# A change to a kernel

A Trainium2 kernel in Tile. Each change is traced through the code before it is run; then its result is given, and at the end why.

## The inputs

From the reference program:

~~~python
D_MODEL = 2048
BATCH = 1
SEQ = 256
DEPTH = 1
GRID_W = 64
WIN_H = 8
WIN_W = 16
Q_BLOCK = 128
HEAD_DIM = 128
NA_WIDTH = D_MODEL // 2
NA_HEADS = NA_WIDTH // HEAD_DIM
SSM_WIDTH = D_MODEL // 4
SSM_CH = 16
SSM_GROUPS = SSM_WIDTH // SSM_CH
SSM_STATE = 64
MEM_WIDTH = D_MODEL // 4
MEM_HEADS = 4
MEM_HEAD_DIM = MEM_WIDTH // MEM_HEADS
N_MEM = 256
MIX_WIDTH = NA_WIDTH + SSM_WIDTH + MEM_WIDTH
IN_WIDTH = 3 * NA_WIDTH + SSM_WIDTH + MEM_WIDTH
D_FF = 4 * D_MODEL
EPS = 1e-6
DT_MIN = 1e-3
DT_MAX = 1e-1
LAM_RE_MAX = -1e-4
kernel_name = "hybrid_natten_s5_memory_block"
_first_inputs = setup_inputs
_narrow_inputs = setup_inputs
~~~

The reference program's inputs, by name, type and shape:

~~~text
x: float32 [1, 256, 2048]
mem: float32 [1, 256, 2048]
norm_mix_pre: float32 [1, 2048]
w_in: float32 [1, 2048, 4096]
na_rpb: float32 [1, 8, 15, 31]
ssm_lam_re: float32 [1, 2, 32, 64]
ssm_lam_im: float32 [1, 2, 32, 64]
ssm_log_dt: float32 [1, 2, 32]
ssm_b_re: float32 [1, 2, 32, 64, 16]
ssm_b_im: float32 [1, 2, 32, 64, 16]
ssm_c_re: float32 [1, 2, 32, 16, 64]
ssm_c_im: float32 [1, 2, 32, 16, 64]
ssm_d: float32 [1, 32, 16]
w_glu: float32 [1, 512, 512]
b_glu: float32 [1, 512]
mem_norm: float32 [1, 2048]
w_mem_kv: float32 [1, 2048, 1024]
out_norm_na: float32 [1, 1024]
out_norm_ssm: float32 [1, 512]
out_norm_mem: float32 [1, 512]
w_out: float32 [1, 2048, 2048]
norm_mix_post: float32 [1, 2048]
norm_mlp_pre: float32 [1, 2048]
w_ff1: float32 [1, 2048, 8192]
w_ff2: float32 [1, 8192, 2048]
norm_mlp_post: float32 [1, 2048]
~~~

## The kernel

This version passes the check below.

~~~python
import math
from contextlib import ExitStack
import numpy as np
import concourse.bass as bass
import concourse.tile as tile
from concourse import mybir
from concourse._compat import with_exitstack
from concourse.masks import make_identity
F32 = mybir.dt.float32
F32R = mybir.dt.float32r
I32 = mybir.dt.int32
AF = mybir.ActivationFunctionType
ALU = mybir.AluOpType
AX = mybir.AxisListType
PSUM = bass.MemoryType.PSUM
S = 256
D = 2048
KT = D // 128
DFF = 4 * D
GRID_W = 64
WIN_H = 8
WIN_W = 16
NAH = 8
MEMH = 4
EPS = 1e-6
LAM_RE_MAX = -1e-4
SCALE = 128 ** -0.5
MASKED = -3.0e38
CH = 8
G1 = 14
HALF = DFF // 2 // 128
GLU_AT = 4
V_PRE, V_MEM, V_NA, V_SSM, V_MO, V_POST, V_MLP, V_BGLU, V_D, NV = 0, 16, 32, 40, 44, 48, 64, 80, 84, 88
def plan():
    p = []
    def k_outer(m, cols, rows=KT):
        for k in range(rows):
            p.extend((m, k, c) for c in cols)
    def out_outer(m, cols, ks):
        for c in cols:
            p.extend((m, k, c) for k in ks)
    k_outer("w_in", list(range(24, 28)) + list(range(28, 32)))
    k_outer("w_mem_kv", range(8), KT - 2)
    for cols in (range(4), range(4, 8)):
        for k in range(KT - 2, KT):
            p.extend(("w_mem_kv", k, c) for c in cols)
    for g in range(2):
        k_outer("w_in", range(16 + 4 * g, 20 + 4 * g))
        for h in range(4 * g, 4 * g + 4):
            out_outer("w_in", (h, 8 + h), range(KT))
    out_outer("w_out", range(16), range(12, 16))
    for o in range(0, 16, 2):
        if o == 2 * GLU_AT:
            out_outer("w_glu", range(4), range(4))
        out_outer("w_out", (o, o + 1), range(8))
    out_outer("w_out", range(16), range(8, 12))
    for h in range(2):
        b = HALF * h
        if h == 0:
            k_outer("w_ff1", range(b, b + G1))
            out_outer("w_ff1", range(b + G1, b + HALF), range(KT))
        else:
            out_outer("w_ff1", range(b, b + HALF), range(KT))
        for o in range(4):
            for k in range(b, b + HALF):
                p.extend(("w_ff2", k, c) for c in range(4 * o, 4 * o + 4))
    assert len(p) % CH == 0
    return p
def stream(mats):
    p = plan()
    out = np.empty((len(p) // CH, 128, CH, 128), np.float32)
    flat = {n: w.reshape(w.shape[0] // 128, 128, w.shape[1] // 128, 128) for n, w in mats.items()}
    for i, (m, k, c) in enumerate(p):
        out[i // CH, :, i % CH, :] = flat[m][k, :, c, :]
    return out.reshape(len(p) // CH, 128, CH * 128)
@with_exitstack
def hybrid_kernel(ctx: ExitStack, tc: tile.TileContext, A: dict, out: bass.AP, dbg=None):
    nc = tc.nc
    ctx.enter_context(tc.manual_schedule())
    mult, add, sub = ALU.mult, ALU.add, ALU.subtract
    clk = dict(V=0.0, G=0.0, A=0.0, E=0.0)
    chain = [None, 0.0]
    def book(e, cost):
        t = max(clk[e], clk["E"])
        if chain[0] is not None and chain[0] != e:
            t = max(t, chain[1])
        clk[e] = t + cost
        if chain[0] is not None:
            chain[:] = [e, t + cost + 200.0]
    class Engine:
        def __init__(self, e, raw):
            self.e, self.raw = e, raw
        def __getattr__(self, name):
            f = getattr(self.raw, name)
            e = self.e
            def call(o, *a, **kw):
                n = 1
                for d in o.shape[1:]:
                    n *= d
                if e == "E":
                    m = a[0].shape[-1]
                    if name == "transpose":
                        c = 110.0
                    elif a[0].dtype == F32R:
                        c = n * 0.4225
                    else:
                        c = max(n, 128) * 1.69 * (0.31 if m == 32 else 1.0) if n > 4 else 110.0
                elif name == "tensor_reduce":
                    c = 80 + 1.04 * a[0].shape[1] * a[0].shape[2]
                elif e == "A":
                    c = 175 + 0.76 * n
                elif e == "V":
                    c = (130 if n > 64 else 200) + n * {"tensor_copy": 0.52, "reciprocal": 8.0, "tensor_tensor_scan": 1.1,
                                   "tensor_scalar": 0.7, "memset": 0.3}.get(name, 1.04)
                else:
                    c = 150 + n * {"tensor_scalar": 1.1, "memset": 0.5, "tensor_copy": 1.6}.get(name, 2.25)
                book(e, c)
                return f(o, *a, **kw)
            return call
    V, G, ACT, PE = (Engine(e, r) for e, r in zip("VGAE", (nc.vector, nc.gpsimd, nc.scalar, nc.tensor)))
    const = ctx.enter_context(tc.tile_pool(name="const", bufs=1))
    wpool = ctx.enter_context(tc.tile_pool(name="wpool", bufs=3))
    small = ctx.enter_context(tc.tile_pool(name="small", bufs=4))
    ps = ctx.enter_context(tc.tile_pool(name="ps", bufs=1, space=PSUM))
    def acc():
        return ps.tile([128, 512], F32, name="acc", tag="bank", bufs=6)
    def att():
        return ps.tile([128, 512], F32, name="att", tag="bank", bufs=6)
    def big():
        return ps.tile([128, 1024], F32, name="big", tag="big", bufs=1)
    def tt(eng, o, a, b, op):
        eng.tensor_tensor(o, a, b, op=op)
    def stt(o, a, s, b, op0, op1):
        V.scalar_tensor_tensor(o, a, s, b, op0=op0, op1=op1)
    def ts(o, a, s1, op0, s2=None, op1=None, eng=None):
        if op1 is None:
            (eng or V).tensor_scalar(o, a, s1, None, op0=op0)
        else:
            (eng or V).tensor_scalar(o, a, s1, s2, op0=op0, op1=op1)
    def act(o, i, f=AF.Copy, **kw):
        ACT.activation(o, i, f, **kw)
    def split(h, l, src, g):
        act(h, src, AF.Copy, scale=g)
        stt(l, src, g, h.bitcast(F32), mult, sub)
    BD = const.tile([128, 2, 128], F32, name="BD")
    V.memset(BD, 0.0)
    dummy = small.tile([128, 2], F32, name="dummy", bufs=1)
    act(dummy, BD[:, 0, 0:2], AF.Exp)
    vecs = const.tile([128, NV], F32, name="vecs")
    nc.sync.dma_start(vecs, A["vecs"])
    lam = const.tile([128, 3, 32], F32, name="lam")
    nc.scalar.dma_start(lam, A["lam"])
    def keep_warm(p, n):
        for _ in range(n):
            PE.matmul(p[:, 0:128], BD[:, 0, :], BD[:, 1, :], start=True, stop=True, skip_group_check=True)
    keep_warm(acc(), 18)
    ident = const.tile([128, 128], F32, name="ident")
    make_identity(nc, ident)
    ones = const.tile([128, 2], F32, name="ones")
    G.memset(ones, 1.0)
    mhalf = const.tile([128, 2], F32, name="mhalf")
    G.memset(mhalf, -0.5)
    def col(base, i=0):
        return vecs[:, base + i:base + i + 1]
    tasks = []
    BACK = dict(V=2600.0, G=3000.0, A=2200.0)
    def spawn(gen, pri=1):
        i = sum(1 for t in tasks if t[0] <= pri)
        tasks.insert(i, [pri, gen, clk["E"]])
        return gen
    def live(gen):
        return any(t[1] is gen for t in tasks)
    def step(t):
        chain[:] = ["", clk["E"]]
        try:
            next(t[1])
            t[2] = chain[1]
        except StopIteration:
            tasks[:] = [u for u in tasks if u is not t]
        chain[0] = None
    def tick():
        for t in list(tasks):
            if any(clk[e] - clk["E"] > BACK[e] for e in BACK):
                break
            if t[2] <= clk["E"]:
                step(t)
    def drain(g):
        while live(g):
            for t in list(tasks):
                step(t)
    def wait_for(g):
        while live(g):
            yield
    wsrc = A["w"]
    NCHUNK = wsrc.shape[0]
    AHEAD, PREF = 2, 3
    before_dma, before_conv = {}, {}
    pool_share = [False]
    on_pool = {}
    class W:
        raw = {}
        con = {}
        cur, pos = -1, CH
        nd = nv = 0
    def w_dma(upto):
        while W.nd <= min(upto, NCHUNK - 1):
            c = W.nd
            for f in before_dma.pop(c, ()):
                f()
            W.raw[c] = wpool.tile([128, CH * 128], F32, name="wraw", tag="wraw", bufs=3)
            nc.sync.dma_start(W.raw[c], wsrc[c])
            W.nd += 1
    def w_conv(upto):
        while W.nv <= min(upto, NCHUNK - 1):
            c = W.nv
            w_dma(c)
            for f in before_conv.pop(c, ()):
                f()
            h = wpool.tile([128, CH * 128], F32R, name="wh", tag="wh", bufs=3)
            l = wpool.tile([128, CH * 128], F32R, name="wl", tag="wl", bufs=3)
            r = W.raw.pop(c)
            n = CH * 128
            cuts = [0, 256, n] if c == 0 else [0, n]
            back = {e: clk[e] - clk["E"] for e in "VG"}
            on_pool[c] = False
            for a, b in zip(cuts, cuts[1:]):
                act(h[:, a:b], r[:, a:b])
                tt(G if on_pool[c] else V, l[:, a:b], r[:, a:b], h[:, a:b].bitcast(F32), sub)
            W.con[c] = (h, l)
            W.nv += 1
            w_dma(c + PREF)
    def take(n):
        if W.pos == CH:
            if W.cur >= 0:
                del W.con[W.cur]
            W.cur += 1
            W.pos = 0
            w_conv(W.cur + AHEAD)
            if W.cur > 0:
                tick()
        elif W.pos == CH // 2:
            tick()
        h, l = W.con[W.cur]
        a, b = W.pos * 128, (W.pos + n) * 128
        W.pos += n
        return h[:, a:b], l[:, a:b]
    def mm3(o, wh, wl, xh, xl, start, stop):
        PE.matmul(o, wh, xh, start=start, stop=False, skip_group_check=True)
        PE.matmul(o, wh, xl, start=False, stop=False, skip_group_check=True)
        PE.matmul(o, wl, xh, start=False, stop=stop, skip_group_check=True)
    def mm_tok(o, fh, fl, wh, wl, start, stop):
        PE.matmul(o, fh, wh, start=start, stop=False, skip_group_check=True)
        PE.matmul(o, fh, wl, start=False, stop=False, skip_group_check=True)
        PE.matmul(o, fl, wh, start=False, stop=stop, skip_group_check=True)
    def rms(srcs, inv, name, bank=att, bcast=True, root=None, copy=True):
        p = bank()
        for t in range(2):
            for i, s in enumerate(srcs):
                PE.matmul(p[:, t:t + 1], s[:, t * 128:(t + 1) * 128], ones[:, 0:1], start=(i == 0),
                          stop=(i == len(srcs) - 1), skip_group_check=True)
        v = small.tile([128, 2], F32, name="rv", tag="rv")
        ts(v, p[:, 0:2], inv, mult, EPS, add)
        r = const.tile([128, 2], F32, name="rs_" + name)
        (root or rsqrt)(r, v)
        yield
        if not bcast:
            return r, None
        p = bank()
        for t in range(2):
            PE.matmul(p[:, 256 + t * 128:256 + (t + 1) * 128], r[:, t:t + 1].to_broadcast([128, 128]), ident,
                      start=True, stop=True, skip_group_check=True)
        if not copy:
            return r, p[:, 256:512]
        b = const.tile([128, 256], F32, name="rb_" + name, tag="rb", bufs=3)
        act(b, p[:, 256:512])
        yield
        return r, b
    def run(g):
        while True:
            try:
                next(g)
            except StopIteration as e:
                return e.value
    def rsqrt(r, v):
        h = small.tile([128, 2], I32, name="rh", tag="rh")
        y = small.tile([128, 2], F32, name="ry", tag="ry")
        t = small.tile([128, 2], F32, name="rt", tag="rt")
        ts(h, v.bitcast(I32), 1, ALU.logical_shift_right)
        ts(y.bitcast(I32), h, -1.0, mult, 1597463007.0, add)
        ts(v, v, 0.5, mult)
        for i in range(3):
            tt(V, t, y, y, mult)
            stt(t, t, 1.0 if i < 2 else -1.0, v, mult, mult)
            stt(r if i == 2 else y, t, -1.5 if i < 2 else 1.5, y, add, mult)
    def rsqrt_pool(r, v):
        y = small.tile([128, 2], F32, name="ry", tag="ry")
        t = small.tile([128, 2], F32, name="rt", tag="rt")
        tt(G, y, v, mhalf, ALU.pow)
        tt(V, t, y, y, mult)
        stt(t, t, -0.5, v, mult, mult)
        stt(r, t, 1.5, y, add, mult)
    A1 = ExitStack()
    A2 = ExitStack()
    a1 = A1.enter_context(tc.tile_pool(name="a1", bufs=1, side="left"))
    a2 = A2.enter_context(tc.tile_pool(name="a2", bufs=1, side="right"))
    xH = a1.tile([128, KT, 256], F32R, name="xH", tag="x16", bufs=2)
    xL = a1.tile([128, KT, 256], F32R, name="xL", tag="x16", bufs=2)
    xst, mst = {}, {}
    sums = {}
    def stage_in(store, src, k0, k1):
        q = k0 // 4
        if q not in store:
            store[q] = a1.tile([128, 4, 256], F32, name="xst", tag="xst", bufs=2)
        nc.sync.dma_start(store[q][:, k0 - 4 * q:k1 - 4 * q, :], src[:, k0:k1, :])
    def sumsq(name, src, eng=None, **kw):
        if name not in sums:
            sums[name] = a1.tile([128, 256], F32, name="sum_" + name, tag="sums", bufs=2)
            act(sums[name], src, AF.Square, **kw)
            return
        q = a1.tile([128, 256], F32, name="sq", tag="sq", bufs=2)
        act(q, src, AF.Square, **kw)
        tt(G, sums[name], sums[name], q, add)
    def x_prep(k):
        src = xst[k // 4][:, k % 4, :]
        split(xH[:, k, :], xL[:, k, :], src, col(V_PRE, k))
        sumsq("x", src)
    memS = {}
    def m_prep(k):
        src = mst[k // 4][:, k % 4, :]
        m = a1.tile([128, 2, 256], F32R, name="memS", tag="asb", bufs=4)
        memS[k] = m
        split(m[:, 0, :], m[:, 1, :], src, col(V_MEM, k))
        sumsq("m", src)
    for k0, k1 in ((0, 1), (1, 2), (2, 4), (4, 8), (8, 12), (12, 16)):
        before_dma.setdefault(k0, []).append(lambda k0=k0, k1=k1: stage_in(xst, A["xT"], k0, k1))
    for k0 in range(0, 16, 4):
        before_dma.setdefault(14 + k0, []).append(lambda k0=k0: stage_in(mst, A["memT"], k0, k0 + 4))
    for k in range(KT):
        before_conv.setdefault(k, []).append(lambda k=k: x_prep(k))
        before_conv.setdefault(16 + k, []).append(lambda k=k: m_prep(k))
    n32 = [0]
    def t32(name):
        return const.tile([128, 32], F32, name=name)
    lr, th, r2, lbr, lbi, cfr, cfi = (t32(n) for n in ("lr", "th", "r2", "lbr", "lbi", "cfr", "cfi"))
    pw = const.tile([128, 7, 2, 32], F32, name="pw")
    def s32(name):
        return small.tile([128, 32], F32, name=name, tag=name, bufs=1)
    def exp32(o, x):
        t, n, r, p = s32("et"), s32("en"), s32("er"), s32("ep")
        ni = small.tile([128, 32], I32, name="eni", tag="eni", bufs=1)
        ts(t, x, -87.0, ALU.max, 88.0, ALU.min)
        ts(n, t, 1.4426950408889634, mult, 12582912.0, add)
        ts(n, n, -12582912.0, add)
        stt(r, n, -0.693359375, t, mult, add)
        stt(r, n, 2.12194440054690583e-4, r, mult, add)
        ts(p, r, 1.0 / 5040, mult)
        for c in (1.0 / 720, 1.0 / 120, 1.0 / 24, 1.0 / 6, 0.5, 1.0):
            stt(p, p, c, r, add, mult)
        ts(n, n, 127.0, add, 8388608.0, mult)
        V.tensor_copy(ni, n)
        stt(o, p, 1.0, ni.bitcast(F32), add, mult)
    def lam_task():
        LR, LI, LD = lam[:, 0, :], lam[:, 1, :], lam[:, 2, :]
        dt, mag = s32("dt"), s32("mag")
        exp32(dt, LD)
        yield
        ts(lr, LR, LAM_RE_MAX, ALU.min)
        tt(V, mag, lr, dt, mult)
        exp32(mag, mag)
        yield
        tt(V, th, LI, dt, mult)
        k, r, y, sn, cs = s32("k"), s32("r"), s32("y"), s32("sn"), s32("cs")
        ts(k, th, 2 / math.pi, mult, 12582912.0, add)
        ts(k, k, -12582912.0, add)
        stt(r, k, -1.5703125, th, mult, add)
        stt(r, k, -4.837512969970703125e-4, r, mult, add)
        stt(r, k, -(math.pi / 2 - 1.5703125 - 4.837512969970703125e-4), r, mult, add)
        tt(V, y, r, r, mult)
        sc = [(-1.0) ** i / math.factorial(2 * i + 1) for i in range(6)]
        cc = [(-1.0) ** i / math.factorial(2 * i) for i in range(7)]
        ts(sn, y, sc[5], mult)
        for i in range(4, 0, -1):
            stt(sn, sn, sc[i], y, add, mult)
        tt(V, sn, sn, r, mult)
        tt(V, sn, sn, r, add)
        ts(cs, y, cc[6], mult)
        for i in range(5, 0, -1):
            stt(cs, cs, cc[i], y, add, mult)
        ts(cs, cs, 1.0, add)
        yield
        q, c, s, t = s32("q"), s32("c"), s32("s"), s32("t")
        ts(q, k, 0.25, mult, 12582912.0, add)
        ts(q, q, -12582912.0, add)
        stt(k, q, -4.0, k, mult, add)
        tt(V, q, k, k, mult)
        ts(y, q, 1.0, ALU.is_equal)
        tt(V, k, k, y, mult)
        ts(y, q, 0.0, ALU.is_equal)
        ts(q, q, 4.0, ALU.is_equal)
        tt(V, y, y, q, sub)
        tt(V, c, cs, y, mult)
        tt(V, t, sn, k, mult)
        tt(V, c, c, t, sub)
        tt(V, s, sn, y, mult)
        tt(V, t, cs, k, mult)
        tt(V, s, s, t, add)
        tt(V, lbr, mag, c, mult)
        tt(V, lbi, mag, s, mult)
        tt(V, r2, mag, mag, mult)
        pc, psn = c, s
        for l in range(7):
            a, b = pw[:, l, 0, :], pw[:, l, 1, :]
            tt(V, t, psn, psn, mult)
            tt(V, a, pc, pc, mult)
            tt(V, a, a, t, sub)
            stt(b, pc, 2.0, psn, mult, mult)
            if l == 0:
                tt(V, k, a, a, mult)
                tt(V, t, b, b, mult)
                tt(V, k, k, t, add)
                ts(k, k, -0.5, mult, 1.5, add)
                tt(V, a, a, k, mult)
                tt(V, b, b, k, mult)
            pc, psn = a, b
            if l in (0, 3):
                yield
        yield
        den, a, b = k, s32("ca"), s32("cb")
        li = LI
        tt(V, den, lr, lr, mult)
        tt(V, t, li, li, mult)
        tt(V, den, den, t, add)
        V.reciprocal(den, den)
        ts(r, lbr, -1.0, add)
        tt(V, a, r, lr, mult)
        tt(V, b, lbi, li, mult)
        tt(V, a, a, b, add)
        tt(V, cfr, a, den, mult)
        tt(V, a, lbi, lr, mult)
        tt(V, b, r, li, mult)
        tt(V, a, a, b, sub)
        tt(V, cfi, a, den, mult)
        yield
    def idx(ut, d):
        return slice(ut * 8 + d * 4, ut * 8 + d * 4 + 4)
    bpad, cpad = {}, {}
    def load_b(ut):
        bpad[ut] = a2.tile([128, 2, 2, 4, 32], F32, name="bpad", tag="bpad", bufs=1)
        nc.sync.dma_start(bpad[ut], A["b"][:, ut])
    def load_c(ut):
        cpad[ut] = a2.tile([128, 2, 2, 4, 32], F32, name="cpad", tag="cpad", bufs=1)
        nc.sync.dma_start(cpad[ut], A["c"][:, ut])
    W1, W1T, CC, TAB, HH = {}, {}, {}, {}, {}
    TABOK, units = set(), []
    def bc4(x, d, ut):
        return x[:, idx(ut, d)][:, :, None].to_broadcast([128, 4, 32])
    def prep_b(ut):
        load_b(ut)
        w = W1[ut] = a2.tile([128, 2, 2, 4, 64], F32, name="W1", tag="W1", bufs=1)
        b = bpad[ut]
        for d in range(2):
            ob = w[:, d, :, :, 32:64] if d == 0 else w[:, d, :, :, 0:32]
            ol = w[:, d, :, :, 0:32] if d == 0 else w[:, d, :, :, 32:64]
            t = a2.tile([128, 2, 4, 32], F32, name="pt", tag="pt", bufs=1)
            for (o, s, r_, i_) in ((ob, b[:, d], cfr, cfi), (ol, ob, lbr, lbi)):
                tt(V, t, s, bc4(i_, d, ut)[:, None].to_broadcast([128, 2, 4, 32]), mult)
                tt(V, o, s, bc4(r_, d, ut)[:, None].to_broadcast([128, 2, 4, 32]), mult)
                tt(V, o[:, 0], o[:, 0], t[:, 1], sub)
                tt(V, o[:, 1], o[:, 1], t[:, 0], add)
                yield
        yield
        wt = W1T[ut] = a2.tile([128, 2, 2, 2, 128], F32, name="W1T", tag="W1T", bufs=2)
        for d in range(2):
            p = att()
            for c in range(2):
                for h in range(2):
                    PE.transpose(p[:, (2 * c + h) * 128:(2 * c + h + 1) * 128],
                                 w[:, d, c, 2 * h:2 * h + 2, :].rearrange("p a b -> p (a b)"), ident)
            act(wt[:, d].rearrange("p a b c -> p (a b c)"), p)
            yield
    def prep_c(ut):
        load_c(ut)
        c = cpad[ut]
        cc = CC[ut] = a2.tile([128, 2, 2, 2, 4, 32], F32, name="CC", tag="CC", bufs=1)
        for d in range(2):
            C, L = cc[:, d, 0], cc[:, d, 1]
            G.tensor_copy(C[:, 0], c[:, d, 0])
            ts(C[:, 1], c[:, d, 1], -1.0, mult, 0.0, add, eng=G)
            t = a2.tile([128, 2, 4, 32], F32, name="pt2", tag="pt2", bufs=1)
            tt(G, t, C, bc4(lbi, d, ut)[:, None].to_broadcast([128, 2, 4, 32]), mult)
            tt(G, L, C, bc4(lbr, d, ut)[:, None].to_broadcast([128, 2, 4, 32]), mult)
            tt(G, L[:, 0], L[:, 0], t[:, 1], add)
            tt(G, L[:, 1], L[:, 1], t[:, 0], sub)
            yield
    def k0(ut):
        p = att()
        w, cc = W1[ut], CC[ut]
        for d in range(2):
            for q in range(4):
                b = (32, 64) if d == 0 else (0, 32)
                for c in range(2):
                    PE.matmul(p[32 * q:32 * q + 32, d * 32:d * 32 + 32], w[:, d, c, q, b[0]:b[1]],
                              cc[:, d, 0, c, q, :], start=(c == 0), stop=(c == 1), skip_group_check=True,
                              tile_position=(0, 32 * q))
        for q in range(4):
            r = slice(32 * q, 32 * q + 32)
            act(BD[r, :, r], p[r, 0:64].rearrange("p (a b) -> p a b", a=2))
        stt(BD, ident[:, None, :].to_broadcast([128, 2, 128]), col(V_D, ut), BD, mult, add)
    def table(ut, d):
        T = TAB[ut, d] = a2.tile([128, 2, 4, 128], F32, name="tab", tag="tab", bufs=2)
        t = a2.tile([128, 2, 4, 64], F32, name="tabt", tag="tabt", bufs=1)
        G.memset(T[:, 0, :, 0:1], 1.0)
        G.memset(T[:, 1, :, 0:1], 0.0)
        for l in range(7):
            k = 1 << l
            def p(c):
                return pw[:, l, c, idx(ut, d)][:, None, :, None].to_broadcast([128, 2, 4, k])
            E, O = T[:, :, :, 0:k], T[:, :, :, k:2 * k]
            tt(G, t[:, :, :, 0:k], E, p(1), mult)
            tt(G, O, E, p(0), mult)
            tt(G, O[:, 0], O[:, 0], t[:, 1, :, 0:k], sub)
            tt(G, O[:, 1], O[:, 1], t[:, 0, :, 0:k], add)
            if l in (3, 4, 5):
                yield
        yield
        TABOK.add((ut, d))
    uT = a2.tile([128, 4, 256], F32, name="uT")
    U2 = a2.tile([128, 8, 128], F32, name="U2")
    def unit(ut, d):
        X = big()
        X5 = X.rearrange("p (h c s m) -> p h c s m", h=2, c=2, s=2)
        for c in range(2):
            for q in range(4):
                h = 64 * (q % 2)
                PE.matmul(X5[:, q % 2, c, q // 2, :], W1T[ut][h:h + 64, d, c, q // 2, :], U2[h:h + 64, 2 * ut + q // 2, :],
                          start=True, stop=True, skip_group_check=True)
        T = TAB[ut, d]
        AB = a2.tile([128, 2, 2, 512], F32, name="AB", tag="AB", bufs=2)
        a, b = AB[:, 0], AB[:, 1]
        a4 = a.rearrange("p c (q m) -> p c q m", q=4)
        b4 = b.rearrange("p c (q m) -> p c q m", q=4)
        for c in range(2):
            Xc = X5[:, :, c].rearrange("p h s m -> p s h m")
            tt(V, a4[:, c].rearrange("p (s h) m -> p s h m", s=2), Xc,
               T[:, 0].rearrange("p (s h) m -> p s h m", s=2), mult)
            tt(V, b4[:, c].rearrange("p (s h) m -> p s h m", s=2), Xc,
               T[:, 1].rearrange("p (s h) m -> p s h m", s=2), mult)
        big_free.append(1)
        yield
        tt(V, a[:, 0], a[:, 0], b[:, 1], add if d == 0 else sub)
        tt(V, a[:, 1], a[:, 1], b[:, 0], sub if d == 0 else add)
        for q in range(4):
            i = ut * 8 + d * 4 + q
            for c in range(2):
                z = a[:, c, q * 128:(q + 1) * 128]
                if d:
                    z = z[:, ::-1]
                V.tensor_tensor_scan(z, r2[:, i:i + 1].to_broadcast([128, 128]), z, 0.0, op0=mult, op1=add)
            if q == 0:
                yield
        yield
        Hd = HH[ut, d] = a2.tile([128, 2, 4, 128], F32, name="H", tag="H", bufs=2)
        tt(V, Hd, a4, T[:, 0][:, None].to_broadcast([128, 2, 4, 128]), mult)
        tt(G, b4, a4, T[:, 1][:, None].to_broadcast([128, 2, 4, 128]), mult)
        units.append(1)
        tt(G, Hd[:, 0], Hd[:, 0], b4[:, 1], sub if d == 0 else add)
        tt(G, Hd[:, 1], Hd[:, 1], b4[:, 0], add if d == 0 else sub)
        yield
    yg = a2.tile([128, 4, 256], F32, name="yg")
    yHL = {}
    def ssm_out(ut):
        p = att()
        for i in range(2):
            PE.matmul(p[:, i * 128:(i + 1) * 128], BD[:, i, :], uT[:, ut, i * 128:(i + 1) * 128], start=(i == 0),
                      stop=False, skip_group_check=True)
        for i in range(2):
            for d in range(2):
                lam_c = (d == 0) == (i == 0)
                for c in range(2):
                    for q in range(4):
                        o0, h0, n = (0, 0, 128) if not lam_c else (1, 0, 127) if d == 0 else (0, 1, 127)
                        PE.matmul(p[32 * q:32 * q + 32, i * 128 + o0:i * 128 + o0 + n],
                                  CC[ut][:, d, 1 if lam_c else 0, c, q, :], HH[ut, d][:, c, q, h0:h0 + n],
                                  start=False, stop=(d == 1 and c == 1), skip_group_check=True,
                                  tile_position=(0, 32 * q))
        y = a2.tile([128, 256], F32, name="gy", tag="gy", bufs=1)
        t = a2.tile([128, 256], F32, name="gt", tag="gt", bufs=1)
        act(y, p[:, 0:256])
        act(t, p[:, 0:256], AF.Square)
        h_free.update((2 * ut, 2 * ut + 1))
        yield
        ts(t, t, 0.044715, mult, 1.0, add, eng=G)
        tt(G, t, t, y, mult)
        act(t, t, AF.Tanh, scale=math.sqrt(2.0 / math.pi))
        yield
        stt(yg[:, ut, :], t, 1.0, y, add, mult)
        if dbg:
            dbg(f"y{ut}", y)
        yield
    ssm_done = []
    def tab_task():
        for n in range(8):
            while n - len(units) >= 2:
                yield
            yield from table(n // 2, n % 2)
    prepb, prepc, k0s, unit_end, big_free = set(), set(), set(), set(), []
    def until(f):
        while not f():
            yield
    def prep_task():
        for ut in range(4):
            yield from until(lambda: ut == 0 or ut - 1 in k0s)
            yield from prep_b(ut)
            prepb.add(ut)
    def unit_task(par):
        for n in range(par, 8, 2):
            ut, d = n // 2, n % 2
            yield from until(lambda: ssm_done and ut in prepb and (ut, d) in TABOK and len(big_free) == n
                             and n - len(units) < 2 and (n < 2 or n - 2 in h_free))
            yield from unit(ut, d)
            unit_end.add(n)
    h_free = set()
    def ssm_task():
        for ut in range(4):
            yield from prep_c(ut)
            yield from until(lambda: ut in prepb)
            k0(ut)
            k0s.add(ut)
            yield
            yield from until(lambda: 2 * ut + 1 in unit_end)
            yield from ssm_out(ut)
        yield from ssm_fin()
    def ssm_fin():
        yHL["H"] = a2.tile([128, 4, 256], F32R, name="yH", tag="AB", bufs=2)
        yHL["L"] = a2.tile([128, 4, 256], F32R, name="yL", tag="AB", bufs=2)
        half = const.tile([128, 1], F32, name="half")
        V.memset(half, 0.5)
        for ut in range(4):
            split(yHL["H"][:, ut, :], yHL["L"][:, ut, :], yg[:, ut, :], half)
            yield
    def att_task(qk, vt, bias, hl, name, gcol):
        q, k = qk[:, 0, :], qk[:, 1, :]
        p = att()
        for t in range(2):
            PE.matmul(p[:, t * 256:(t + 1) * 256], q[:, t * 128:(t + 1) * 128], k, start=True, stop=True,
                      skip_group_check=True)
        P = a1.tile([128, 2, 256], F32, name="P", tag="asb", bufs=4)
        Pf = P.rearrange("p a b -> p (a b)")
        if bias is None:
            ts(Pf, p, -SCALE, mult)
        else:
            stt(Pf, p, -SCALE, bias.rearrange("p a b -> p (a b)"), mult, sub)
        mn = small.tile([128, 2], F32, name="mn", tag="mn")
        sm = small.tile([128, 2], F32, name="sm", tag="sm")
        V.tensor_reduce(mn, P, axis=AX.X, op=ALU.min)
        for t in range(2):
            act(P[:, t, :], P[:, t, :], AF.Exp, bias=mn[:, t:t + 1], scale=-1.0, accum_out=sm[:, t:t + 1])
        yield
        V.reciprocal(sm, sm)
        for t in range(2):
            ts(P[:, t, :], P[:, t, :], sm[:, t:t + 1], mult)
        yield
        p = att()
        for kt in range(2):
            for t in range(2):
                PE.transpose(p[:, kt * 256 + t * 128:kt * 256 + (t + 1) * 128], P[:, t, kt * 128:(kt + 1) * 128],
                             ident)
        PT = a1.tile([128, 2, 256], F32, name="PT", tag="asb", bufs=4)
        act(PT.rearrange("p a b -> p (a b)"), p)
        yield
        p = att()
        for kt in range(2):
            PE.matmul(p[:, 0:256], vt[:, kt, :], PT[:, kt, :], start=(kt == 0), stop=(kt == 1),
                      skip_group_check=True)
        if gcol is None:
            act(hl, p[:, 0:256])
        else:
            split(hl[0], hl[1], p[:, 0:256], gcol)
        sumsq(name, p[:, 0:256])
        yield
    def first():
        yield from lam_task()
        spawn(tab_task(), 7)
        spawn(prep_task(), 6)
        spawn(unit_task(0), 4)
        spawn(unit_task(1), 4)
    spawn(first(), 2)
    st = spawn(ssm_task(), 5)
    st_rx = {}
    def rx_task():
        yield
        st_rx["t"], st_rx["b"] = yield from rms([sums["x"]], 1.0 / D, "x", acc)
    pu = big()
    pq = [att(), att()]
    def g0out(o):
        return pu[:, o * 256:(o + 1) * 256] if o < 4 else pq[(o - 4) // 2][:, (o % 2) * 256:(o % 2) * 256 + 256]
    for k in range(KT):
        if k == 14:
            rx = spawn(rx_task(), pri=1)
        for o in range(8):
            wh, wl = take(1)
            mm3(g0out(o), wh, wl, xH[:, k, :], xL[:, k, :], start=(k == 0 and o % 2 == 0), stop=(k == KT - 1))
    qkm = a1.tile([128, MEMH, 2, 256], F32, name="qkm")
    drain(rx)
    def g0_evac():
        b = st_rx["b"]
        tt(V, uT, pu.rearrange("p (a b) -> p a b", a=4), b[:, None, :].to_broadcast([128, 4, 256]), mult)
        for j in range(2):
            tt(V, qkm[:, 2 * j:2 * j + 2, 0, :], pq[j].rearrange("p (a b) -> p a b", a=2),
               b[:, None, :].to_broadcast([128, 2, 256]), mult)
        yield
        for q in range(4):
            for i in range(2):
                o = U2[64 * (q % 2) + 32 * i:64 * (q % 2) + 32 * i + 32, q // 2:8:2, :]
                s = uT[32 * q:32 * q + 32, :, i * 128:(i + 1) * 128]
                if i:
                    act(o, s)
                else:
                    V.tensor_copy(o, s)
            if q == 1:
                yield
        ssm_done.append(1)
        if dbg:
            dbg("uT", uT.rearrange("p a b -> p (a b)"))
        yield
    ge = spawn(g0_evac(), pri=1)
    def rm_task():
        yield
        st_rx["mt"], st_rx["mb"] = yield from rms([sums["m"]], 1.0 / D, "m")
    pk = [acc(), acc()]
    pv = [acc(), acc()]
    def mem_k(k):
        for o in range(4):
            wh, wl = take(1)
            m = memS[k]
            mm3(pk[o // 2][:, (o % 2) * 256:(o % 2) * 256 + 256], wh, wl, m[:, 0, :], m[:, 1, :],
                start=(k == 0 and o % 2 == 0), stop=(k == KT - 1))
    def mem_v(k):
        wh, wl = take(4)
        m = memS[k]
        for t in range(2):
            s = slice(t * 128, (t + 1) * 128)
            mm_tok(pv[t], m[:, 0, s], m[:, 1, s], wh, wl, start=(k == 0), stop=(k == KT - 1))
    for k in range(KT):
        if k == 14:
            rm = spawn(rm_task(), pri=1)
        if k < KT - 2:
            mem_k(k)
            mem_v(k)
    for f in (mem_k, mem_v):
        for k in range(KT - 2, KT):
            f(k)
    drain(ge)
    drain(rm)
    pool_share[0] = True
    mixm = a1.tile([128, 2, MEMH, 256], F32R, name="mixm")
    yna = a1.tile([128, NAH, 256], F32, name="yna")
    rsX, rbX = st_rx["t"], st_rx["b"]
    memt = []
    vm = a1.tile([128, 2, 512], F32, name="v", tag="v", bufs=2)
    for j in range(2):
        tt(V, qkm[:, 2 * j:2 * j + 2, 1, :], pk[j].rearrange("p (a b) -> p a b", a=2),
           st_rx["mb"][:, None, :].to_broadcast([128, 2, 256]), mult)
    for t in range(2):
        act(vm[:, t, :], pv[t], AF.Copy, scale=st_rx["mt"][:, t:t + 1])
    def mem_task():
        for h in range(MEMH):
            yield from att_task(qkm[:, h], vm[:, :, h * 128:(h + 1) * 128], None, (mixm[:, 0, h, :], mixm[:, 1, h, :]),
                                "mo", col(V_MO, h))
        r, b = yield from rms([sums["mo"]], 1.0 / 512, "mo")
        st_rx["mo"] = b
    mt = spawn(mem_task(), pri=1)
    naT = []
    biasT = {}
    def load_bias(h):
        biasT[h] = a1.tile([128, 2, 256], F32, name="bias", tag="xst", bufs=2)
        nc.sync.dma_start(biasT[h], A["bias"][h])
    for g in range(2):
        pv2 = [acc(), acc()]
        for k in range(KT):
            wh, wl = take(4)
            for t in range(2):
                s = slice(t * 128, (t + 1) * 128)
                mm_tok(pv2[t], xH[:, k, s], xL[:, k, s], wh, wl, start=(k == 0), stop=(k == KT - 1))
        vt = a1.tile([128, 2, 512], F32, name="v", tag="v", bufs=2)
        for t in range(2):
            act(vt[:, t, :], pv2[t], AF.Copy, scale=rsX[:, t:t + 1])
        for h in range(4 * g, 4 * g + 4):
            load_bias(h)
            pp = acc()
            for j in range(2):
                for k in range(KT):
                    wh, wl = take(1)
                    mm3(pp[:, j * 256:(j + 1) * 256], wh, wl, xH[:, k, :], xL[:, k, :], start=(k == 0),
                        stop=(k == KT - 1))
            qk = a1.tile([128, 2, 256], F32, name="qk", tag="qk", bufs=2)
            tt(V, qk, pp.rearrange("p (a b) -> p a b", a=2), rbX[:, None, :].to_broadcast([128, 2, 256]), mult)
            hh = h % 4
            naT.append(spawn(att_task(qk, vt[:, :, hh * 128:(hh + 1) * 128], biasT[h], yna[:, h, :], "na", None),
                             pri=1))
    drain(mt)
    acc1 = a1.tile([128, 16, 256], F32, name="acc1", tag="x16", bufs=2)
    mixn = a1.tile([128, 2, NAH, 256], F32R, name="mixn", tag="x16", bufs=2)
    def na_fin():
        for h in range(NAH):
            yield from wait_for(naT[h])
            split(mixn[:, 0, h, :], mixn[:, 1, h, :], yna[:, h, :], col(V_NA, h))
            yield
        r, b = yield from rms([sums["na"]], 1.0 / 1024, "na")
        st_rx["na"] = b
    nf = spawn(na_fin(), pri=1)
    def pair2(ap, o):
        return ap[:, o:o + 2, :].rearrange("p a b -> p (a b)")
    for o in range(0, 16, 2):
        pp = acc()
        for j in range(2):
            for k in range(4):
                wh, wl = take(1)
                mm3(pp[:, j * 256:(j + 1) * 256], wh, wl, mixm[:, 0, k, :], mixm[:, 1, k, :], start=(k == 0),
                    stop=(k == 3))
        tt(V, acc1[:, o:o + 2, :], pp.rearrange("p (a b) -> p a b", a=2),
           st_rx["mo"][:, None, :].to_broadcast([128, 2, 256]), mult)
    drain(nf)
    mixs = {}
    def glu():
        yH, yL = yHL["H"], yHL["L"]
        pz = [acc(), acc()]
        for o in range(4):
            for k in range(4):
                wh, wl = take(1)
                mm3(pz[o // 2][:, (o % 2) * 256:(o % 2) * 256 + 256], wh, wl, yH[:, k, :], yL[:, k, :],
                    start=(k == 0), stop=(k == 3))
        def fin():
            hb = const.tile([128, 4], F32, name="hb")
            ts(hb, vecs[:, V_BGLU:V_BGLU + 4], 0.5, mult)
            g4 = const.tile([128, 4], F32, name="g4")
            ts(g4, vecs[:, V_SSM:V_SSM + 4], 0.25, mult)
            for o in range(4):
                t = a2.tile([128, 256], F32, name="gt", tag="gt", bufs=1)
                act(t, pz[o // 2][:, (o % 2) * 256:(o % 2) * 256 + 256], AF.Tanh, bias=hb[:, o:o + 1], scale=0.5)
                stt(yg[:, o, :], t, 1.0, yg[:, o, :], add, mult)
                sumsq("s", yg[:, o, :], scale=0.25)
                if o % 2:
                    yield
            yield
            r, b = yield from rms([sums["s"]], 1.0 / 512, "s")
            mixs["H"] = a2.tile([128, 4, 256], F32R, name="mixsH", tag="AB", bufs=2)
            mixs["L"] = a2.tile([128, 4, 256], F32R, name="mixsL", tag="AB", bufs=2)
            for o in range(4):
                tt(V, yg[:, o, :], yg[:, o, :], b, mult)
                split(mixs["H"][:, o, :], mixs["L"][:, o, :], yg[:, o, :], g4[:, o:o + 1])
                yield
            if dbg:
                dbg("ys", yg.rearrange("p a b -> p (a b)"))
        return spawn(fin(), pri=1)
    gl = None
    for o in range(0, 16, 2):
        if o == 2 * GLU_AT:
            drain(st)
            gl = glu()
        pp = acc()
        for j in range(2):
            for k in range(8):
                wh, wl = take(1)
                mm3(pp[:, j * 256:(j + 1) * 256], wh, wl, mixn[:, 0, k, :], mixn[:, 1, k, :], start=(k == 0),
                    stop=(k == 7))
        t = a1.tile([128, 2, 256], F32, name="wt", tag="asb", bufs=4)
        tt(V, t, pp.rearrange("p (a b) -> p a b", a=2), st_rx["na"][:, None, :].to_broadcast([128, 2, 256]), mult)
        tt(G, acc1[:, o:o + 2, :], acc1[:, o:o + 2, :], t, add)
    drain(gl)
    pool_share[0] = False
    last = {}
    s2 = a1.tile([128, 2, 256], F32, name="s2")
    def post2(o):
        yield
        a = acc1[:, o:o + 2, :]
        if o == 0:
            act(s2, a, AF.Square)
        else:
            q = a1.tile([128, 2, 256], F32, name="sq2", tag="asb", bufs=4)
            act(q, a, AF.Square)
            if o < 12:
                tt(G, s2, s2, q, add)
            else:
                last[o] = q
        for j in range(2):
            ts(acc1[:, o + j, :], acc1[:, o + j, :], col(V_POST, o + j), mult, 0.0, add, eng=G)
        yield
    for o in range(0, 16, 2):
        pp = acc()
        for j in range(2):
            for k in range(4):
                wh, wl = take(1)
                mm3(pp[:, j * 256:(j + 1) * 256], wh, wl, mixs["H"][:, k, :], mixs["L"][:, k, :], start=(k == 0),
                    stop=(k == 3))
            if o == 14:
                tt(V, acc1[:, o + j, :], pp[:, j * 256:(j + 1) * 256], acc1[:, o + j, :], add)
        if o < 14:
            a = acc1[:, o:o + 2, :]
            tt(V, a, pp.rearrange("p (a b) -> p a b", a=2), a, add)
            pt = spawn(post2(o), 1)
    drain(pt)
    A2.close()
    B = ExitStack()
    bp = B.enter_context(tc.tile_pool(name="bp", bufs=1, side="right"))
    x1 = bp.tile([128, KT, 256], F32, name="x1")
    for k in range(0, KT, 4):
        nc.sync.dma_start(x1[:, k:k + 4, :], A["xT"][:, k:k + 4, :])
    hH = bp.tile([128, KT, 256], F32R, name="hH")
    hL = bp.tile([128, KT, 256], F32R, name="hL")
    q = a1.tile([128, 2, 256], F32, name="sq2", tag="asb", bufs=4)
    for j in range(2):
        act(q[:, j, :], acc1[:, 14 + j, :], AF.Square)
    q12 = last[12]
    r1, b1 = run(rms([s2[:, 0, :], s2[:, 1, :], q12[:, 0, :], q12[:, 1, :], q[:, 0, :], q[:, 1, :]], 1.0 / D, "r1",
                     root=rsqrt_pool, copy=False))
    for j in (14, 15):
        act(acc1[:, j, :], acc1[:, j, :], AF.Copy, scale=col(V_POST, j))
    if dbg:
        dbg("m1", acc1.rearrange("p a b -> p (a b)"))
    def h_prep(k):
        t = acc1[:, k, :]
        tt(V, t, t, b1, mult)
        tt(V, x1[:, k, :], x1[:, k, :], t, add)
        split(hH[:, k, :], hL[:, k, :], x1[:, k, :], col(V_MLP, k))
    for k in range(3):
        h_prep(k)
    pg = [acc() for _ in range(4)] + [att()]
    pb = big()
    pg += [pb[:, 0:512], pb[:, 512:1024]]
    def g1out(o):
        return pg[o // 2][:, (o % 2) * 256:(o % 2) * 256 + 256]
    for k in range(KT):
        if 0 < k < KT - 2:
            h_prep(k + 2)
        for o in range(G1):
            wh, wl = take(1)
            mm3(g1out(o), wh, wl, hH[:, k, :], hL[:, k, :], start=(k == 0 and o % 2 == 0), stop=(k == KT - 1))
    A1.close()
    C = ExitStack()
    cp = C.enter_context(tc.tile_pool(name="cp", bufs=1, side="left"))
    fH = cp.tile([128, HALF, 256], F32R, name="fH", tag="fH")
    fL = cp.tile([128, HALF, 256], F32R, name="fL", tag="fL")
    x1t = cp.tile([128, 2, D], F32, name="x1t")
    facc = cp.tile([128, 2, D], F32, name="facc")
    g3t = {}
    def load_g3(o):
        g3t[o] = cp.tile([128, 512], F32, name="g3", tag="g3", bufs=2)
        nc.sync.dma_start(g3t[o], A["g3"][:, o * 512:(o + 1) * 512].to_broadcast([128, 512]))
    fs = small.tile([128, 2, 4], F32, name="fs", bufs=1)
    def f_evac(src, o):
        r = cp.tile([128, 512], F32, name="fr", tag="fr", bufs=2)
        f = cp.tile([128, 512], F32, name="ff", tag="ff", bufs=2)
        act(r, src, AF.Relu)
        tt(V, f, r, r, mult)
        act(pair2(fH, o), r, AF.Square)
        tt(V, pair2(fL, o), f, pair2(fH, o).bitcast(F32), sub)
    def g1_evac():
        for o in range(0, G1, 2):
            src = pg[o // 2][:, 0:512]
            f_evac(src, o)
            yield
    s3 = cp.tile([128, 256], F32, name="s3")
    def x1_task():
        for k in range(KT):
            if k == 0:
                act(s3, x1[:, 0, :], AF.Square)
            else:
                q = cp.tile([128, 256], F32, name="sq3", tag="sq3", bufs=1)
                act(q, x1[:, k, :], AF.Square)
                tt(G, s3, s3, q, add)
            if k % 2 == 1:
                p = att()
                for t in range(2):
                    for j in range(2):
                        PE.transpose(p[:, t * 256 + j * 128:t * 256 + (j + 1) * 128],
                                     x1[:, k - 1 + j, t * 128:(t + 1) * 128], ident)
                act(x1t[:, :, (k - 1) * 128:(k + 1) * 128], p.rearrange("p (t n) -> p t n", t=2))
                yield
        rt, _ = yield from rms([s3], 1.0 / D, "r2", bcast=False)
        st_rx["r2"] = rt
    ge = spawn(g1_evac(), 2)
    for half in range(2):
        o0 = G1 if half == 0 else 0
        for o in range(o0, HALF, 2):
            if half == 0 and o == o0 + 4:
                drain(ge)
                xt = spawn(x1_task(), 3)
            pp = acc()
            for j in range(2):
                for k in range(KT):
                    wh, wl = take(1)
                    mm3(pp[:, j * 256:(j + 1) * 256], wh, wl, hH[:, k, :], hL[:, k, :], start=(k == 0),
                        stop=(k == KT - 1))
            f_evac(pp, o)
        if half == 0:
            drain(xt)
        for o in range(4):
            po = [acc(), acc()]
            for k in range(HALF):
                wh, wl = take(4)
                for t in range(2):
                    s = slice(t * 128, (t + 1) * 128)
                    mm_tok(po[t], fH[:, k, s], fL[:, k, s], wh, wl, start=(k == 0), stop=(k == HALF - 1))
            c = slice(o * 512, (o + 1) * 512)
            if half == 1:
                load_g3(o)
            for t in range(2):
                if half == 0:
                    act(facc[:, t, c], po[t])
                else:
                    tt(V, facc[:, t, c], po[t], facc[:, t, c], add)
                    q = cp.tile([128, 512], F32, name="ff", tag="ff", bufs=2)
                    act(q, facc[:, t, c], AF.Square, accum_out=fs[:, t, o:o + 1])
                    if o < 3:
                        tt(G, facc[:, t, c], facc[:, t, c], g3t[o][:, :], mult)
        if half == 0:
            fH = cp.tile([128, HALF, 256], F32R, name="fH", tag="fH")
            fL = cp.tile([128, HALF, 256], F32R, name="fL", tag="fL")
    rt = st_rx["r2"]
    r22, r24, v, r = (small.tile([128, 2], F32, name=n, bufs=1) for n in ("r22", "r24", "fv", "fr2"))
    tt(V, r22, rt, rt, mult)
    tt(V, r24, r22, r22, mult)
    lastf = [cp.tile([128, 512], F32, name="fr", tag="fr", bufs=2) for _ in range(2)]
    V.tensor_reduce(v, fs, axis=AX.X, op=add)
    tt(V, v, v, r24, mult)
    ts(v, v, 1.0 / D, mult, EPS, add)
    rsqrt_pool(r, v)
    tt(V, r, r, r22, mult)
    o, c = 3, slice(3 * 512, 4 * 512)
    for t in range(2):
        tt(G, lastf[t], facc[:, t, c], g3t[3][:, :], mult)
    for o in range(4):
        for t in range(2):
            c = slice(o * 512, (o + 1) * 512)
            if o == 1:
                act(facc[:, t, c], facc[:, t, c], AF.Copy, scale=r[:, t:t + 1])
                tt(G, facc[:, t, c], facc[:, t, c], x1t[:, t, c], add)
            else:
                stt(facc[:, t, c], facc[:, t, c] if o < 3 else lastf[t], r[:, t:t + 1], x1t[:, t, c], mult, add)
    for o in (0, 2, 1, 3):
        for t in range(2):
            c = slice(o * 512, (o + 1) * 512)
            nc.sync.dma_start(out[t, :, c], facc[:, t, c])
    C.close()
    B.close()
PERM = np.concatenate([np.arange(0, S, 2), np.arange(1, S, 2)])
def arrange(inputs):
    I = {k: np.asarray(v) for k, v in inputs.items()}
    f = lambda n: I[n][0]
    def fmajor(a):
        return np.ascontiguousarray(a.T.reshape(KT, 128, a.shape[0]).transpose(1, 0, 2))
    def cols(v):
        return v.reshape(-1, 128).T
    A = {}
    A["w"] = stream({n: f(n) for n in ("w_in", "w_mem_kv", "w_glu", "w_out", "w_ff1", "w_ff2")})
    A["xT"] = fmajor(I["x"][0][PERM])
    A["memT"] = fmajor(I["mem"][0])
    A["vecs"] = np.ascontiguousarray(np.concatenate(
        [cols(f(n)) for n in ("norm_mix_pre", "mem_norm", "out_norm_na", "out_norm_ssm", "out_norm_mem",
                              "norm_mix_post", "norm_mlp_pre", "b_glu")] + [cols(f("ssm_d").reshape(-1))], axis=1))
    A["g3"] = np.ascontiguousarray(f("norm_mlp_post").reshape(1, D))
    def per_state(v):
        return v.reshape(2, 4, 4, 2, 64).transpose(3, 4, 1, 0, 2).reshape(128, 32)
    ldt = np.broadcast_to(f("ssm_log_dt")[:, :, None], (2, 32, 64))
    A["lam"] = np.ascontiguousarray(np.stack([per_state(f("ssm_lam_re")), per_state(f("ssm_lam_im")), per_state(ldt)],
                                             axis=1))
    def blocks(re, im):
        z = np.zeros((2, 64, 4, 2, 2, 4, 2, 16), np.float32)
        for c, a in enumerate((re, im)):
            a = a.reshape(2, 4, 4, 2, 64, 16).transpose(3, 4, 1, 0, 2, 5)
            for j in range(2):
                z[j, :, :, :, c, :, j, :] = a[j]
        return z.reshape(128, 4, 2, 2, 4, 32)
    A["b"] = blocks(f("ssm_b_re"), f("ssm_b_im"))
    A["c"] = blocks(f("ssm_c_re").transpose(0, 1, 3, 2), f("ssm_c_im").transpose(0, 1, 3, 2))
    rows = S // GRID_W
    kh, kw = min(WIN_H, rows), WIN_W
    t = np.arange(S)
    r, c = t // GRID_W, t % GRID_W
    r0, c0 = np.clip(r - kh // 2, 0, rows - kh), np.clip(c - kw // 2, 0, GRID_W - kw)
    inside = ((r[None] >= r0[:, None]) & (r[None] < r0[:, None] + kh)
              & (c[None] >= c0[:, None]) & (c[None] < c0[:, None] + kw))
    dr = np.clip(r[None] - r[:, None] + WIN_H - 1, 0, 2 * WIN_H - 2)
    dc = np.clip(c[None] - c[:, None] + WIN_W - 1, 0, 2 * WIN_W - 2)
    b = np.where(inside[None], f("na_rpb")[:, dr, dc], np.float32(MASKED))
    b = b[:, PERM][:, :, PERM].reshape(NAH, 2, 128, S).transpose(0, 2, 1, 3)
    A["bias"] = np.ascontiguousarray(b.astype(np.float32, copy=False))
    return A
def kernel(**inputs):
    import concourse.bacc as bacc
    from concourse.bass_utils import run_bass_kernel_spmd
    arrays = {f"in_{k}_dram": v for k, v in arrange(inputs).items()}
    nc = bacc.Bacc("TRN2", target_bir_lowering=False, num_devices=1)
    A = {k[3:-5]: nc.dram_tensor(k, v.shape, mybir.dt.from_np(v.dtype), kind="ExternalInput").ap()
         for k, v in arrays.items()}
    out = nc.dram_tensor("out_0_dram", (2, 128, D), F32, kind="ExternalOutput").ap()
    with tile.TileContext(nc) as tc:
        hybrid_kernel(tc, A, out)
    r = run_bass_kernel_spmd(nc, [arrays], core_ids=[0])
    y = np.asarray(r.results[0]["out_0_dram"])
    return np.ascontiguousarray(y.transpose(1, 0, 2)).reshape(1, S, D)
~~~

## The check

Each version is built for the chip and then run in the instruction-level simulator with its race detector on. The run must end, and the outputs must be finite and agree with the reference within bounds. A version can fail by a data race, a semaphore race, a deadlock, NaN or inf, wrong values, a read of memory that it has not written, or a refusal by the build. The simulator fills memory that was never written with NaN and refuses most reads of bytes that still belong to an earlier tile. Tile gives a tile its slot at its first write; tiles of one tag take their slots in the order in which the code first writes them, while other ready work may be reordered; a deadlock over slots is found when the kernel is built. The race detector takes semaphore waits and drains, with what follows from them, as order. Queue order serves between TensorE's matmuls and transposes, except in the row-tile case below; on another engine it does not order a compute instruction's write after an earlier compute instruction's read, whatever the distance. It also counts as data races, when nothing orders them, two engines on one PSUM bank and 32-partition quadrant, reads included; two matmuls from different row tiles of one tiling mode into one bank and quadrant; and two Pool instructions in which different Q7 cores both read or both write the same 16 partitions, the cores being counted from each operand's start partition. A wait on an engine's compute instruction covers its earlier compute instructions. Most reads of SBUF or PSUM bytes last written under another tensor's name are refused, padding included.

## Change 1, to the kernel above

~~~diff
--- before.py
+++ after.py
@@ -164,9 +164,9 @@
         return vecs[:, base + i:base + i + 1]
     tasks = []
     BACK = dict(V=2600.0, G=3000.0, A=2200.0)
-    def spawn(gen, pri=1):
+    def spawn(gen, pri=1, uses="VA"):
         i = sum(1 for t in tasks if t[0] <= pri)
-        tasks.insert(i, [pri, gen, clk["E"]])
+        tasks.insert(i, [pri, gen, clk["E"], uses])
         return gen
     def live(gen):
         return any(t[1] is gen for t in tasks)
@@ -180,9 +180,7 @@
         chain[0] = None
     def tick():
         for t in list(tasks):
-            if any(clk[e] - clk["E"] > BACK[e] for e in BACK):
-                break
-            if t[2] <= clk["E"]:
+            if t[2] <= clk["E"] and all(clk[e] - clk["E"] < BACK[e] for e in t[3]):
                 step(t)
     def drain(g):
         while live(g):
@@ -680,12 +678,12 @@
         yield
     def first():
         yield from lam_task()
-        spawn(tab_task(), 7)
-        spawn(prep_task(), 6)
-        spawn(unit_task(0), 4)
-        spawn(unit_task(1), 4)
-    spawn(first(), 2)
-    st = spawn(ssm_task(), 5)
+        spawn(tab_task(), 7, "G")
+        spawn(prep_task(), 6, "VA")
+        spawn(unit_task(0), 4, "VG")
+        spawn(unit_task(1), 4, "VG")
+    spawn(first(), 2, "V")
+    st = spawn(ssm_task(), 5, "GA")
     st_rx = {}
     def rx_task():
         yield
~~~

### Trace

1. The hunks in order.
 - `spawn` gains `uses="VA"` and stores it as a fourth list element, `t[3]`. No tile is touched.
 - `tick` loses the global `break`. Each task is now gated by its own engines: `t[2] <= clk["E"] and all(clk[e] - clk["E"] < BACK[e] for e in t[3])`. This changes the order in which instructions are emitted, and with it tags `bank`, `big`, `tab`, `AB`, `H`, `W1`, `CC` and all constants shared between tasks.
 - `first` and its children get strings: `tab_task` "G", `prep_task` "VA", `unit_task` "VG", `first` "V", `ssm_task` "GA".

2. List shape. `step` uses `t[1]`, `t[2]`; `live` uses `t[1]`; the priority test uses `t[0]`. A fourth element disturbs none of them, and `spawn(rx_task(), pri=1)` takes the default.

3. What the old `break` did besides limiting backlog: tasks are visited in priority order, and one engine over its limit stopped everything behind it. Any cross-task order that no flag enforces rested on that. The flags present are `prepb`, `k0s`, `TABOK`, `units`, `unit_end`, `h_free`, `big_free`, `ssm_done`.

4. Slot tags under the looser order. Could unit n+1 overtake unit n, so that `2 * ut + 1 in unit_end` says nothing of unit 2·ut? The two unit tasks are adjacent in `tasks` with one gate string "VG". Each step of the second is booked after the same step of the first, so its `t[2]` is later and its gate no easier. Unit 2 cannot start before unit 1 ends, by `n - 2 in h_free`. So `H` (2 slots), `AB` (2) and `tab` (2, held by `n - len(units) >= 2`) keep their lifetimes.

5. `W1` and `CC` have one slot each. `prep_b(ut)` waits for `ut - 1 in k0s`; `prep_c(ut)` follows `ssm_out(ut - 1)` in one generator. These orders are explicit.

6. Constants shared between tasks. `lbr`, `lbi`, `cfr`, `cfi`, `r2`, `pw` are written only by `lam_task`. `prep_task`, `tab_task` and `unit_task` are spawned after `yield from lam_task()`, so they follow. `ssm_task` is different: it is spawned straight away, beside `first`. Its first act is `yield from prep_c(ut)`, with no `until` before it. `prep_c` issues `tt(G, t, C, bc4(lbi, d, ut)...)` and `tt(G, L, C, bc4(lbr, d, ut)...)`. The writers are `tt(V, lbr, mag, c, mult)` and `tt(V, lbi, mag, s, mult)`, in the fourth step of `lam_task` (yields before it: after each `exp32`, after `cs`). Question: can `ssm_task` now take its first step before that fourth step?

7. The clocks by hand, up to the first loop.
 - `keep_warm(acc(), 18)`: 18 × 128 × 1.69 = 3893.8, so E = 3893.8. Both tasks get `t[2]` = 3893.8.
 - Per chunk, E advances 24 × 256 × 0.4225 = 2595.8.
 - Per chunk from 1 on, V takes 396.2 (`split`) + 1195.0 (conversion) = 1591.2.
 - Per chunk, A takes 2 × 369.6 + 953.2 = 1692.4.
 - G takes 726 from chunk 1 on.
 - Chunk 0 with its two cuts leaves V = 5615.0 and A = 5761.1.

8. The ticks, with AHEAD = 2.
 - Chunk 0, middle: E = 5191.7, V = 8797.4, A = 9145.8. V is 3606 ahead, A 3954. Nothing steps in either version.
 - Chunk 1, start: E = 6489.6, V = 10388.6, A = 10838.2. Nothing steps.
 - Chunk 1, middle: E = 7787.5. V is 2601.0 ahead, just over 2600; A is 3051 ahead. Nothing steps.
 - Chunk 2, start: E = 9085.4, V = 11979.8, A = 12530.6. Nothing steps.
 - Chunk 2, middle: E = 10383.4. V is 1596 ahead, A 2147 (< 2200), G is behind E. `first` (priority 2) steps: `exp32(dt, LD)` is 5 `ts` at 222.4, 9 `stt` at 233.3 and a copy at 216.6, about 3428. V becomes about 15408.

9. Same tick, next task `ssm_task`. Before the change V is now 5025 ahead of E, over 2600, so the loop breaks and `ssm_task` does not step. After the change its gate is "GA": G is behind E, A is still 2147 ahead, and `t[2]` = 3893.8 is below 10383.4. It steps. `prep_c(0)` emits `load_c(0)`, the copy and negation, then the product with `bc4(lbi, 0, 0)`. At this point only one step of `lam_task` has been emitted, and `lbi` has no writer anywhere earlier.

10. Could Tile move the read behind the later V write? The code runs inside `tc.manual_schedule()`, and dependencies come from the accesses traced so far. A read traced before the write makes the write wait for the read, not the reverse. `lbi` and `lbr` are constants with no memset, so the bytes read were never written.

11. Does the old order hold after that tick? `t[2]` of `first` is then 15608. V recovers about 1005 per chunk from 5025, so E passes 15608 while V is still about 3000 ahead. `first` is ready again before the old loop lets anything through, which closes the doubt that the old version had the same early read.

12. PSUM `bank`. `pq` holds two slots until the first step of `g0_evac`, and `pk`, `pv` take four more. A "GA" step of `k0` while `g0_evac` is held would ask for a seventh. `k0(0)` needs `0 in prepb`, well behind `lam_task`, whose V work fits poorly into the first sixteen chunks. This is possible only on other timings, and lies later than step 9.

13. Weighing. The unordered read of `lbi`, then `lbr`, follows from fixed arithmetic at emission time, so it is certain on every run. It comes before any slot question in the order of emission, though a deadlock over slots would be found first, when the kernel is built. NaN in `CC` and the output would only be its consequence. The forecast is a read of memory never written, in the Pool product with `lbi` in the first `prep_c`.

Verdict before the run: it reads memory that it has not written, or goes out of bounds (chance of passing: 3 in 100).

### Result

The version read memory that it had not written, or went out of bounds.

~~~text
RuntimeError: Attempt to read data for sbuf tensor lbi_117 (id: 19) accessed memory that's uninitialized
~~~

## Trying a fix

Steps 6 to 9 found it: `lbi_117` in the message is the constant `lbi`, read by the first `prep_c` before `lam_task` writes it. A repair must order `ssm_task` behind `first`; waiting inside `ssm_task` covers `lbr` too, keeps every gate, and keeps `st` for `drain(st)`.

~~~diff
--- before.py
+++ after.py
@@ -620,4 +620,5 @@
     h_free = set()
     def ssm_task():
+        yield from wait_for(lam_gen)
         for ut in range(4):
             yield from prep_c(ut)
@@ -683,5 +684,5 @@
         spawn(unit_task(0), 4, "VG")
         spawn(unit_task(1), 4, "VG")
-    spawn(first(), 2, "V")
+    lam_gen = spawn(first(), 2, "V")
     st = spawn(ssm_task(), 5, "GA")
     st_rx = {}
~~~

`first` stays live until all of `lam_task` is emitted, so both products in `prep_c` follow the writes of `lbi` and `lbr`. `drain` steps every task, so the wait cannot stall it. The remaining risk is the looser order: a seventh `bank` tile before `g0_evac`, or attention tasks held back behind unit work until `xst` or `asb` slots deadlock. `prep_task` shares the gate of `g0_evac`, so `k0` should not overtake it; passing is the likelier outcome. Chance of passing: 77 in 100.

The patched version passed the check.

The run confirms that `ssm_task` held behind `first` passes the check; it was not run on a chip. The patch cures the fault with every gate string kept. It gives up the overlap of `load_c(0)` and the Pool copies with `lam_task`, and waits for the `pw`, `cfr` and `cfi` work too, which `prep_c` does not read. A wait in `prep_c`, ahead of its first `tt(G, ...)`, would be narrower, but is untested.

## Why change 1 failed

Tile takes dependencies from accesses in the order in which the code emits them, so a read emitted before its constant's only write gets no order after it. Before the change the `break` in `tick`, taken while V was over its limit, kept the first step of `ssm_task` behind the writes of `lbi` and `lbr` in `lam_task`, since `first` is visited ahead of it in priority order; the gate "GA" ignores V. On a chip (not run) the code would form `CC` from whatever SBUF held, so the results would be harmed.

The trace in hindsight. The forecast was right. Steps 8 and 9 decided it; their clock values recount exactly, as do those of step 7.

Step 3 is false in "Any cross-task order that no flag enforces rested on that": the children of `first` follow `lam_task` because they are spawned after it, as step 6 says.

Step 11 counts one of three gaps. Recounted, `first` gets its next steps at the middles of chunks 5, 9 and 14, with V still over 2600 ahead at every tick before it is ready, so its conclusion holds.

Step 12 leans on a guess, "fits poorly". The patched version keeps the same gates and passed, which settles the slot doubts of steps 4, 5 and 12 for its own order of emission, in which the first `prep_c` comes later than under change 1.

To carry over. When a change loosens a throttle that decides the order in which generator tasks emit Tile instructions, list each tile, constants included, that one task writes and another reads, and find the flag or spawn point that puts the write first. An order that only the old backlog limit happened to give can be lost with the change.
